# A change to a kernel

A Trainium2 kernel in raw Bass. Each change is traced through the code before it is run; then its result is given, and at the end why.

## The inputs

From the reference program:

~~~python
D_MODEL = 1024
BATCH = 1
SEQ = 256
DEPTH = 1
DEC_BATCH = 8
DEC_SEQ = 1
PAST_LEN = 2048
PAGE_SIZE = 128
CONV_CH = 384
CONV_WIDTH = 31
DIL_GROUPS = ((128, 1), (512, 4), (2048, 16))
DIL_HPG = 4
DIL_HEAD_DIM = 32
DIL_HEADS = 12
DIL_WIDTH = 384
MOBA_HEADS = 4
MOBA_HEAD_DIM = 64
MOBA_WIDTH = 256
MOBA_BLOCK = 256
MOBA_TOP_K = 3
MOBA_Q_CHUNK = 32
FF_HIDDEN = 4 * D_MODEL
N_BRANCH = 3
REL_BUCKETS = 32
REL_MAX_EXACT = 16
REL_MAX_DIST = 2048
N_ATT_HEADS = DIL_HEADS + MOBA_HEADS
NORM_EPS = 1e-6
IN_COLS = 2 * CONV_CH + 3 * DIL_WIDTH + 3 * MOBA_WIDTH + N_BRANCH * D_MODEL
kernel_name = 'gated_parallel_conv_dilated_moba_decoder_step'
F32 = jnp.float32
~~~

The reference program's inputs, by name, type and shape:

~~~text
x_prompt: float32 [1, 256, 1024]
x_sample: float32 [8, 1, 1024]
state_conv: float32 [1, 8, 30, 384]
state_dil_k0: float32 [1, 8, 128, 4, 32]
state_dil_v0: float32 [1, 8, 128, 4, 32]
state_dil_k1: float32 [1, 8, 512, 4, 32]
state_dil_v1: float32 [1, 8, 512, 4, 32]
state_dil_k2: float32 [1, 8, 2048, 4, 32]
state_dil_v2: float32 [1, 8, 2048, 4, 32]
cache_k: float32 [1, 160, 128, 4, 64]
cache_v: float32 [1, 160, 128, 4, 64]
page_table: int32 [8, 16]
rel_bias: float32 [32, 16]
norm_mix_g: float32 [1, 1024]
w_in: float32 [1, 1024, 5760]
b_gate: float32 [1, 3072]
conv_w: float32 [1, 31, 384]
conv_b: float32 [1, 384]
conv_ln_g: float32 [1, 384]
conv_ln_b: float32 [1, 384]
w_conv_out: float32 [1, 384, 1024]
dil_qn_g: float32 [1, 32]
dil_kn_g: float32 [1, 32]
w_dil_out: float32 [1, 128, 1024]
moba_qn_g: float32 [1, 64]
moba_kn_g: float32 [1, 64]
w_moba_out: float32 [1, 256, 1024]
w_out: float32 [1, 1024, 1024]
norm_ffn_g: float32 [1, 1024]
w_ff1: float32 [1, 1024, 4096]
w_ff2: float32 [1, 4096, 1024]
~~~

## The kernel

This version passes the check below. Parts that the changes do not touch are left out, as marked.

~~~python
from contextlib import ExitStack
import concourse.bass as bass
import numpy as np
from concourse import mybir
F32 = mybir.dt.float32
F32R = mybir.dt.float32r
I32 = mybir.dt.int32
U32 = mybir.dt.uint32
ALU = mybir.AluOpType
ACT = mybir.ActivationFunctionType
AX = mybir.AxisListType
P = 128
D = 1024
KD = D // P
SEQ, NS = 256, 8
T = SEQ + NS
C, KC, TAPS = 384, 3, 31
HALO = TAPS - 1
GROUPS = ((128, 1), (512, 4), (2048, 16))
NG, HPG, DH = 3, 4, 32
MH, ME, MW = 4, 64, 256
PAST, PAGE, BLOCK, TOPK = 2048, 128, 256, 3
NB = PAST // BLOCK
ROWS = 16
FF = 4 * D
FT = FF // P
BUCKETS, EXACT, MAXD = 32, 16, 2048
EPS = 1e-6
NEG = -1e30
TW = SEQ + P - 1
# ... lines 31 to 37 stand in the diff
Q_UNITS = [0, 1, 6, 7, 8]
QK = [0, 1, 2, 3, 6, 7, 8, 9, 10, 11]
BATCHES = [(0, 1), (2, 3), (4, 5, 6), (7, 8, 9)]
BATCH = [b for b, qs in enumerate(BATCHES) for _ in qs]
# ... lines 42 to 44 left out
for _k, _w in (("ident", P), ("eps", 1), ("sub8", 1), ("ones", P), ("sum32", DH), ("sum64", DH),
# ... lines 46 to 54 left out
for _k, _w in (("g_mix", KD), ("g_ffn", KD), ("b_gate", 3 * KD), ("conv_w", KC * TAPS), ("conv_b", KC),
# ... lines 56 to 64 left out
def shape_constants():
# ... lines 66 to 70 left out
    put("ident", np.eye(P))
# ... lines 72 to 87 left out
    for m in range(TW):
        d = 255 - m
        hot[bucket(d), OH_TOE + m] = 1.0
        for g, (w, dil) in enumerate(GROUPS):
            if d < 0 or d % dil or d > w:
# ... lines 93 to 98 left out
    for g, (w, dil) in enumerate(GROUPS):
        for i in range(P):
            hot[g * BUCKETS + bucket((P - i) * dil), OH_DIL + i] = 1.0
# ... lines 102 to 105 left out
def build_layer(nc, A, O):
    base = -(-nc.sbuf_base // 32) * 32
    room = nc.sbuf_usable_end - base
    scratch = nc.dram_tensor("bias_rows", [16, TW], F32).ap()
    with ExitStack() as ctx:
# ... lines 111 to 119 left out
            return t
        def sem(name):
            return ctx.enter_context(nc.semaphore(name))
        xT = sb("xT", [P, KD, T])
# ... lines 124 to 129 stand in the diff
        rawlo = [sb(f"rawlo{s}", [P, 3 * D], F32R, at=raw_at + s * 3 * D * 4) for s in range(3)]
        acts_at = place[0]
        acts = [sb(f"acts{k}", [P, KD, T], F32R) for k in range(2)]
        whi = [sb(f"whi{s}", [P, KD, P], F32R) for s in range(WR)]
# ... lines 134 to 141 left out
        uext = sb("uext", [P, KC, HALO + SEQ])
        usx = sb("usx", [P, KC, NS, TAPS])
# ... lines 144 to 150 left out
        scv = sb("scv", [NS * HALO // 2, 2, C], at=el_at + 2 * 640 * 4)
        unat = sb("unat", [HALO, C], at=el_at + 2048 * 4)
# ... lines 153 to 155 left out
        kv = [sb(f"kv{s}", [P, ROWS * MW]) for s in range(2)]
        kv.append(sb("kv2", [P, ROWS * MW], at=gates_at))
        stk = sb("stk", [P, NG, NS, P], at=gates_at + 4 * T * 4)
        stv = sb("stv", [P, NG, NS, P], at=kv_at)
        spread_at = place[0]
        stdc = sb("stdc", [3 * DH, 2, T])
        q2 = sb("q2", [2 * DH, 640], F32R)
# ... lines 163 to 167 left out
        tabm = sb("tabm", [P, 4 * MH + NG * HPG])
        bias = sb("bias", [P, 92])
        ptab = sb("ptab", [P, NS], I32)
        pidx = sb("pidx", [P, NS], I32)
        sm = sb("sm", [P, NS, ROWS * MH])
        sdp = sb("sd", [P, NG * 32 + DH - HPG])
        sd = sdp[:, 0:NG * 32]
        vo = sb("vo", [P, MW])
        vod = sb("vod", [P, MW])
        pnd = sb("pnd", [P, NG, NS])
        pnm = sb("pnm", [P, 2, NS])
        rnd = sb("rnd", [P, NG * NS, HPG])
# ... lines 180 to 193 left out
        t1 = sb("t1", [P, NG, 32])
# ... lines 195 to 204 left out
        ws = [[sb(f"ws{k}_{s}", [P, KD, P], F32R) for s in range(4)] for k in range(2)]
# ... lines 206 to 213 left out
        ps = ctx.enter_context(nc.psum_tensor("ps", [P, 8, 512], F32))
# ... lines 215 to 218 left out
        ident, ones = cst("ident"), cst("ones")
        ps_l = ps[:, 4:8, :].rearrange("p a b -> p (a b)")
        first_in, const_in, page_in, hot_in, small_in, state_in = (sem(n) for n in (
            "first_in", "const_in", "page_in", "hot_in", "small_in", "state_in"))
        unit_in = [sem(f"unit_in{u}") for u in range(3)]
        x_in = [sem(f"x_in{t}") for t in range(3)]
        w_in = [sem(f"w_in{s}") for s in range(3)]
        wo_in = [sem(f"wo_in{s}") for s in range(2)]
# ... lines 227 to 238 stand in the diff
        m_sum, inv_ready = sem("m_sum"), sem("inv_ready")
        z_done, z_evac = sem("z_done"), sem("z_evac")
        sq_ready, ms_done, std_done, qn_done = sem("sq_ready"), sem("ms_done"), sem("std_done"), sem("qn_done")
        rstd_done, expanded = sem("rstd_done"), sem("expanded")
        q2_clear, q2_hi, q_split, pick_ready = sem("q2_clear"), sem("q2_hi"), sem("q_split"), sem("pick_ready")
        nat_done, nat_evac = sem("nat_done"), sem("nat_evac")
        qb_done, prod_done, kred_done = sem("qb_done"), sem("prod_done"), sem("kred_done")
        padded, u_ready, conv_done, tap_ready = sem("padded"), sem("u_ready"), sem("conv_done"), sem("tap_ready")
        conv_step = [sem(f"conv_step{c}") for c in range(KC)]
        dve = sem("dve_step")
        new_prod, new_ready, new_dot, new_read = sem("new_prod"), sem("new_ready"), sem("new_dot"), sem("new_read")
        rows_placed, route_ready, route_dot, sel_ready, sel_turned, selT_ready, sel_spread, sel_read = (sem(n) for n in (
            "rows_placed", "route_ready", "route_dot", "sel_ready", "sel_turned", "selT_ready", "sel_spread", "sel_read"))
        mc_ready, mc_turned, dg_ready, max_spread, sub_ready, exp_done, sum_ready, den_dot, den_read = (
            sem(n) for n in ("mc_ready", "mc_turned", "dg_ready", "max_spread", "sub_ready", "exp_done",
                             "sum_ready", "den_dot", "den_read"))
        pvd_done, pvm_done, so_ready = sem("pvd_done"), sem("pvm_done"), sem("so_ready")
        vo_ready, vt_done, vod_ready, vd_turned, smz_clear = (sem(n) for n in (
            "vo_ready", "vt_done", "vod_ready", "vd_turned", "smz_clear"))
        mean_done, xc_ready, csq_ready, var_done, cstd, cy_ready, cyn, csg, cact_ready = (sem(n) for n in (
            "mean_done", "xc_ready", "csq_ready", "var_done", "cstd", "cy_ready", "cyn", "csg", "cact_ready"))
        score_done, l_read, l_ready, p_exp, p_ready, pt_done, pt_evac, o_done, o_evac = (sem(n) for n in (
            "score_done", "l_read", "l_ready", "p_exp", "p_ready", "pt_done", "pt_evac", "o_done", "o_evac"))
        gate_ready, br_done, br_read, m_ready = sem("gate_ready"), sem("br_done"), sem("br_read"), sem("m_ready")
        wo_done, x1_ready, x1_squared, x1_added, x1_summed, x1_std = (sem(n) for n in (
            "wo_done", "x1_ready", "x1_squared", "x1_added", "x1_summed", "x1_std"))
        h_hi, h_lo = sem("h_hi"), sem("h_lo")
        hi_ready, lo_ready, ff_done, bank_free = (sem(n) for n in (
            "hi_ready", "lo_ready", "ff_done", "bank_free"))
        ahi_ready, ra_ready, a_ready = sem("ahi_ready"), sem("ra_ready"), sem("a_ready")
        y_added, y_turned, y_evac = sem("y_added"), sem("y_turned"), sem("y_evac")
# ... lines 270 to 286 left out
        NAT = ([("q", U_MQ + t, 384 + P * t) for t in range(2)] + [("k", U_MK + t, 384 + P * t) for t in range(2)]
# ... lines 288 to 291 left out
        IT_SK, IT_V, ITEMS = NS, NS + 1, 2 * NS + 1
        SLOT = [0, 1, 2, 0, 1, 2, 0, 1] + [2] + [0, 1, 0, 1, 0, 1, 1, 0]
        kv_parts = [1] * 8 + [3] + [1] * 8
        kv_arrived = [16 * sum(kv_parts[k] for k in range(s + 1) if SLOT[k] == SLOT[s]) for s in range(ITEMS)]
        SPREAD_BANK = [4, 4, 5, 5] * 2 + [6, 4, 5, 6, 4, 5, 6, 4]
        SPREAD_WAITS = [0] * 4 + [2, 2, 4, 4] + [0, 6, 8, 9, 10, 11, 12, 13]
        NAT_AT = {3.5: (0, 1), 10: (2, 3), 11: (4,), 12: (5,), 15: (6, 7), 17: (8,), 18: (9,), 19: (10, 11),
# ... lines 299 to 317 stand in the diff
            if u < NU:
                part = raw3(u // 3, rawlo if low else raw)
            else:
# ... lines 321 to 336 left out
        def tap_buffer(k):
            return rx[:, 0:SEQ] if k % 3 == 2 else squ[:, k % 3, 0:SEQ]
# ... lines 339 to 348 left out
        def square(q):
            return rx[:, :] if q % 3 == 2 else squ[:, q % 3]
# ... lines 351 to 354 left out
        def load_bias(eng, b):
            w = SUB[b]
            rows = el[b % 2][:, :].rearrange("p (h g c) -> p h g c", g=4, c=w)
            for k, h in enumerate(HEADS[b]):
                src = bass.AP(scratch.tensor, h * TW + SEQ - w, [[1, P], [HPG * TW, 4], [1, w]])
                eng.dma_start(rows[:, k], src).then_inc(e_in[b % 2], 16)
        @block.sync
        def _(sp):
# ... lines 363 to 366 left out
            def load(c):
# ... lines 368 to 377 left out
                elif c < 15:
                    k = CHUNK_ORDER[c]
                    sp.dma_start(raw3(c), w_in_v[:, :, k * C:(k + 1) * C]).then_inc(w_in[c % 3], 16)
                elif c == BR0:
                    sp.dma_start(rawb(c), w_co).then_inc(w_in[c % 3], 16)
                elif c == BR1:
# ... lines 384 to 393 left out
            def copy_state(n):
                for g in (1, 2):
                    w = GROUPS[g][0]
                    for src, dst in ((state[g][0], state[g][2]), (state[g][1], state[g][3])):
                        a = src.rearrange("l n w h e -> (l n) (w h e)")[bass.ds(n, 1), P:w * P]
                        b = dst.rearrange("l n w h e -> (l n) (w h e)")[bass.ds(n, 1), 0:(w - 1) * P]
                        sp.dma_start(b, a).then_inc(copied, 16)
            for c in list(range(BR0)) + [BR1, BR0, WO0]:
                load(c)
                if c == 4:
# ... lines 404 to 409 stand in the diff
                        t0 = 0 if w > P else 1
                        for src, o in ((knat, O[f"dk{g}_p"]), (vnat, O[f"dv{g}_p"])):
                            sp.dma_start(o.rearrange("l b (t p) h e -> p (l b t) (h e)", p=P),
                                         src[:, t0:2, g * P:(g + 1) * P]).then_inc(stored, 16)
# ... lines 414 to 416 left out
                    for src, o in ((knat, O["k_p"]), (vnat, O["v_p"])):
                        sp.dma_start(o.rearrange("l b (t p) h e -> p (l b t) (h e)", p=P),
                                     src[:, :, 384:640]).then_inc(stored, 16)
# ... lines 420 to 422 left out
                if c == 11:
# ... lines 424 to 426 left out
                    sp.dma_start(o[:, HALO - 1, :], snat[:, 1280:1664]).then_inc(conv_stored, 16)
                    sp.dma_start(o[:, 0:HALO - 1, :],
                                 A["state_conv"].rearrange("l n t c -> (l n) t c")[:, 1:HALO, :]).then_inc(conv_stored, 16)
                    sp.wait_ge(stored, 16 * 16)
# ... lines 431 to 439 stand in the diff
                        sp.dma_start(stv[:, g], src[:, 0]).then_inc(sv_in, 16)
            load(NCH - 1)
            load(NCH - 2)
            def load_ff(i, s, second):
                if second:
                    c = i * 4 + s
                    src = w2_v[:, (s % 2) * 16:(s % 2) * 16 + 16, bass.ds(i * 256 + (s // 2) * P, P)]
                    sp.dma_start(fraw[s][:, :].rearrange("p (k n) -> p k n", n=P), src).then_inc(fw_in[s], 16)
                else:
                    src = w1_v[:, :, bass.ds(i * 1024 + s * 256, 256)]
                    sp.dma_start(fraw[s][:, :].rearrange("p (k n) -> p k n", n=256), src).then_inc(fw_in[s], 16)
            sp.wait_ge(br_done, KD)
            for s in range(4):
# ... lines 453 to 455 left out
                if s == 2:
                    for src, dst in ((state[0][0], state[0][2]), (state[0][1], state[0][3])):
                        a = src.rearrange("l n w h e -> (l n) (w h e)")[:, P:P * P]
# ... lines 459 to 469 left out
            def store_y(m):
                sp.wait_ge(y_evac, m + 1)
                sp.dma_start(yp[:, :, bass.ds(m * P, P)], ynat[:, bass.ds(m * 3, 2), :]).then_inc(y_stored, 16)
                sp.dma_start(ys[:, bass.ds(m * P, P)], ynat[0:NS, bass.ds(m * 3 + 2, 1), :].rearrange(
# ... lines 474 to 496 left out
        def _(pool):
# ... lines 498 to 503 left out
            for a in range(4):
                pool.dma_start(tabm[a * BUCKETS:(a + 1) * BUCKETS, a * MH:(a + 1) * MH],
                               A["rel_bias"][:, NG * HPG:]).then_inc(tab_in, 16)
# ... lines 507 to 515 stand in the diff
                n = s - IT_V
                if s == 2:
                    pool.wait_ge(x_turned, 5)
# ... lines 519 to 526 stand in the diff
                    pool.wait_ge(pvm_done, n - 1)
                elif n == 6:
# ... lines 529 to 543 stand in the diff
                                   ).then_inc(wlo_ready, 1)
            def new_products():
                pool.wait_ge(z_evac, U_B)
                pool.wait_ge(qn_done, len(QK))
# ... lines 548 to 550 left out
                a = pnd[:, :, :].rearrange("p g n -> p (g n)").unsqueeze(2).broadcast_to([P, NG * NS, HPG])
                b = cst("hmask").unsqueeze(1).broadcast_to([P, NG * NS, HPG])
# ... lines 553 to 556 left out
            def gate_sample():
                pool.wait_ge(z_evac, U_G)
                pool.tensor_tensor(usx[:, :, :, HALO], ca[:, :, SEQ:T], cb[:, :, SEQ:T], ALU.mult).then_inc(u_ready, 1)
            def gate_prompt(c):
                pool.tensor_tensor(uext[:, c, HALO:], ca[:, c, 0:SEQ], cb[:, c, 0:SEQ], ALU.mult).then_inc(u_ready, 1)
# ... lines 562 to 564 left out
                pool.tensor_tensor(ca[:, 2, 0:SEQ], ca[:, 2, 0:SEQ], tap_buffer(k), ALU.add).then_inc(conv_step[2], 1)
            for u in range(NU + KD):
                low(u)
                for k in ADD_AT.get(u, ()):
# ... lines 569 to 574 stand in the diff
                    pool.wait_ge(qb_done, 2 * NS)
                    pool.memset(smz[:, :, :], 0.0).then_inc(smz_clear, 1)
                if u == U_G + 3:
                    new_products()
                if u == U_G + 2:
                    gate_sample()
                    gate_prompt(0)
                if u == U_G + 3:
                    gate_prompt(1)
# ... lines 584 to 594 stand in the diff
                ins.then_inc(x_turned, 1)
                for t in range(2):
                    pe.wait_ge(x_in[t], 16)
                    for i in range(KD):
                        at = i % 2 * SEQ + t * P
                        ins = pe.transpose(ps[:, i // 2, at:at + P], xnat[:, t, i * P:(i + 1) * P], ident)
                        if t and i % 2:
                            ins.then_inc(x_turned, 1)
# ... lines 603 to 608 stand in the diff
                elif i == 5:
                    pe.wait_ge(x_out_dve, 3)
                elif i == 7:
                    pe.wait_ge(h_ready, 1)
                for t, n in ((2, NS), (0, P), (1, P)):
                    ins = pe.transpose(ps[:, H_BANK[i], t * P:t * P + n], xs[0:n, t, i * P:(i + 1) * P], ident[0:n, 0:n])
                ins.then_inc(h_turned, 1)
            def bias_tables():
# ... lines 617 to 621 left out
                pe.wait_ge(tab_in, 16 * (4 + NG))
# ... lines 623 to 625 left out
                pe.matmul(ps[:, 3, 64:64 + NG * HPG], hot[0:NG * BUCKETS, OH_DIL:OH_DIL + P],
                          tabm[0:NG * BUCKETS, 4 * MH:], start=True, stop=True)
# ... lines 628 to 645 left out
            def mean_square(b):
# ... lines 647 to 649 left out
                for i, q in enumerate(BATCHES[b]):
# ... lines 651 to 654 left out
            def expand(q):
# ... lines 656 to 660 left out
                elif i == 0 and b:
# ... lines 662 to 666 left out
            def natural(i):
                kind, u, _ = NAT[i]
                bank = 2 + i % 2
                if i in (2, 3):
                    pe.wait_ge(bias_copied, 2)
                elif i > 3 and NAT[i - 2][0] == "q":
                    pe.wait_ge(q_split, sum(x[0] == "q" for x in NAT[:i - 1]))
                elif i > 3:
# ... lines 675 to 677 left out
                elif kind == "v":
                    pe.wait_ge(z_evac, u + 1)
                if kind in "kv":
                    for t in range(2):
                        pe.transpose(ps[:, bank, t * P:(t + 1) * P], qkv[:, u, t * P:(t + 1) * P], ident)
                if kind in "qkv":
                    ins = pe.transpose(ps[0:NS, bank, 256:384], qkv[:, u, SEQ:T], ident)
                elif kind == "s":
                    pe.wait_ge(state_in, 16)
                    for t in range(2):
                        ins = pe.transpose(ps[:, bank, t * 120:(t + 1) * 120], scv[:, t, u * P:(u + 1) * P],
                                           ident[0:120, 0:120])
                else:
                    pe.wait_ge(u_ready, u + 2)
                    pe.transpose(ps[0:HALO, bank, 0:P], uext[:, u, SEQ:SEQ + HALO], ident)
                    ins = pe.transpose(ps[0:NS, bank, 256:384], usx[:, u, :, HALO], ident)
                ins.then_inc(nat_done, 1)
            def spread_query(n):
# ... lines 696 to 703 left out
                pe.matmul(spread_bank(n), sel, q2[:, lo:hi], start=True, stop=True).then_inc(qb_done, 1)
# ... lines 705 to 716 left out
            def turn_selection():
                pe.wait_ge(sel_ready, 1)
                pe.transpose(ps[0:NB, 3, 392:424], selb[:, :], ident[0:32, 0:32]).then_inc(sel_turned, 1)
# ... lines 720 to 722 left out
            def turn_max():
                pe.wait_ge(sel_read, 1)
                pe.wait_ge(mc_ready, 2)
                pe.transpose(ps[0:64, 3, 256:384], mc[:, :], ident).then_inc(mc_turned, 1)
# ... lines 727 to 729 left out
            def denominators():
                pe.wait_ge(sum_ready, 2)
                pe.wait_ge(cstd, 1)
                pe.matmul(ps[:, 2, 0:64], ones, ssum[:, :], start=True, stop=True).then_inc(den_dot, 1)
# ... lines 734 to 740 stand in the diff
                            n = 4 * half + j
                            ins = pe.matmul(ps[j * DH:(j + 1) * DH, 5, half * P:(half + 1) * P],
                                            sdp[:, g * 32 + 4 * n:g * 32 + 4 * n + DH], stv[:, g, n],
# ... lines 744 to 750 stand in the diff
                ins.then_inc(vd_turned, 1)
            def values_moba(n):
                it = IT_V + n
                if n == 0:
                    pe.wait_ge(exp_done, 4)
                elif n == 4:
                    pe.wait_ge(vo_ready, 1)
                pe.wait_ge(kv_in[SLOT[it]], kv_arrived[it])
                vv = kv[SLOT[it]][:, :].rearrange("p (r c) -> p r c", c=MW)
# ... lines 760 to 770 left out
            def conv_mean():
                pe.wait_ge(conv_done, 1)
                for c in range(KC):
                    pe.wait_ge(conv_step[c], TAPS)
# ... lines 775 to 782 left out
            def scores(b):
                if b == 0:
                    pe.wait_ge(mc_ready, 2)
                    pe.wait_ge(conv_done, 1)
                    pe.wait_ge(qn_done, len(QK))
# ... lines 788 to 795 stand in the diff
                    for k, h in enumerate(HEADS[b]):
                        r = slice(h * DH, (h + 1) * DH)
                        pe.matmul(out[:, k, g], qkv[r, U_DQ + g, qs], qkv[r, U_DK + g, 0:w], start=True, stop=True)
                for k, h in enumerate(HEADS[b]):
                    r = slice(h % 2 * ME, (h % 2 + 1) * ME)
                    ins = pe.matmul(out[:, k, 3], qkv[r, U_MQ + h // 2, qs], qkv[r, U_MK + h // 2, 0:w], start=True, stop=True)
# ... lines 802 to 811 stand in the diff
                        ins.then_inc(pt_done, 1)
            def values_prompt(t):
                pe.wait_ge(pt_evac, 12 if t else 4)
# ... lines 815 to 818 left out
                steps = [(g, k) for g in range(NG) for k in range(t + 1)]
                for i, (g, k) in enumerate(steps):
# ... lines 821 to 831 left out
            def branches(i):
                if i == 0:
                    pe.wait_ge(so_ready, 2)
                    pe.wait_ge(o_evac, 2)
# ... lines 836 to 853 left out
                exact(ps[:, 6 + i % 2, 0:T], NU + i, None if i else m_ready).then_inc(wo_done, 1)
            def sum_x1():
                pe.wait_ge(x1_added, KD - 2)
# ... lines 857 to 866 stand in the diff
                if at in MEAN_AT:
                    mean_square(MEAN_AT[at])
                for i in NAT_AT.get(at, ()):
# ... lines 870 to 886 left out
                if at in TURN_AT:
                    turn_probs(TURN_AT[at])
                if at in SCORES_AT:
                    scores(SCORES_AT[at])
                if at in VALUES_AT:
                    values_prompt(VALUES_AT[at])
                if at in SUM_AT:
                    if SUM_AT[at] == 4:
                        turn_sums(0)
                    values_moba(SUM_AT[at])
                if at == DIL_AT:
                    values_dilated()
                if at == TURN_DIL_AT:
                    turn_dilated()
                if at == TURN_SUM_AT:
                    turn_sums(1)
                if at == MEAN_CONV_AT:
                    conv_mean()
                if at == VAR_CONV_AT:
                    conv_var()
                if at == DEN_AT:
# ... lines 908 to 917 left out
            def product(bank, s, rhs, first, last):
                for k in range(KD):
                    for a, b in ((0, 0), (0, 1), (1, 0)):
                        ins = pe.matmul(ps[:, bank, 0:T], ws[a][s][:, k], rhs[b][k],
# ... lines 922 to 932 left out
            def turn_output(i, m):
                pe.wait_ge(y_added, i * 2 + m + 3)
                for t, n in ((0, P), (1, P), (2, NS)):
                    ins = pe.transpose(ps[0:n, 6 + m, t * P:(t + 1) * P], yT[:, m, t * P:t * P + n], ident)
# ... lines 937 to 957 left out
        def _(sc):
# ... lines 959 to 962 left out
            for k, t in enumerate((2, 0, 1)):
# ... lines 964 to 975 left out
            def x_out(b):
                sc.wait_ge(x_turned, b + 2)
                sc.copy(xT[:, 2 * b:2 * b + 2, 0:SEQ], ps[:, b, :].rearrange("p (a c) -> p a c", a=2)
                        ).then_inc(x_out_act, 1)
            def high(u):
                c = u // 3 if u < NU else WO0 + (u - NU) // 3
                if c == 0:
                    sc.wait_ge(unit_in[u], 16)
                elif c > WO0:
                    sc.wait_ge(wo_in[c - WO0 - 1], 16)
                else:
                    sc.wait_ge(w_in[c % 3], arrived[c])
                if WR <= u < NU + WR:
                    sc.wait_ge(z_done, u - WR + 1)
                elif u >= NU + WR:
                    sc.wait_ge(wo_done, u - NU - WR + 1)
# ... lines 992 to 999 stand in the diff
                "(s q) c -> q s c", s=2)).then_inc(state_in, 16)
            for u in range(1, WR):
                high(u)
            def take(j):
# ... lines 1004 to 1018 left out
                if j == U_G:
                    sc.wait_ge(rows_out, 16)
                if j == U_G + KD:
                    sc.wait_ge(kred_done, 6)
                if j == U_G + KD + 4:
                    sc.wait_ge(kred_done, NS + 1)
                if j < 15:
                    sc.copy(qkv[:, j], z).then_inc(z_evac, 1)
                elif j < U_A:
                    sc.activation(cb[:, j - U_B], z, ACT.Sigmoid).then_inc(z_evac, 1)
                elif j < U_G:
# ... lines 1030 to 1038 left out
            def natural_out(i):
                kind, u, col = NAT[i]
                bank = 2 + i % 2
                sc.wait_ge(nat_done, i + 1)
                if i == 0:
                    sc.wait_ge(q2_clear, 1)
                    sc.wait_ge(const_in, 16)
                    sc.copy(pickq[:, :], cst("pickq", 2 * DH)).then_inc(pick_ready, 1)
                if kind == "q":
                    sc.copy(q2[0:NS, col:col + P], ps[0:NS, bank, 256:384]).then_inc(q2_hi, 1)
                    return
                if kind in "kv":
                    dst = knat if kind == "k" else vnat
                    sc.copy(dst[:, :, col:col + P], ps[:, bank, 0:256].rearrange("p (t c) -> p t c", t=2))
                if kind == "u":
                    sc.copy(unat[:, col:col + P], ps[0:HALO, bank, 0:P])
                if kind == "s":
                    sc.copy(usx[:, u, :, 0:HALO], ps[:, bank, 0:240].rearrange("p (n t) -> p n t", n=NS)
                            ).then_inc(nat_evac, 1)
                else:
                    off = {"k": 0, "v": 640, "u": 1280}[kind] + col
                    sc.copy(snat[:, off:off + P], ps[0:NS, bank, 256:384]).then_inc(nat_evac, 1)
            def place_rows():
                sc.wait_ge(qn_done, len(QK))
                sc.copy(ps[:, 7, 0:64], bias[:, 0:64])
                sc.copy(ps[:, 7, 64:64 + KC * TAPS], param[:, POFF["conv_w"][0]:POFF["conv_w"][1]]).then_inc(rows_placed, 1)
# ... lines 1065 to 1077 left out
            def dilated_out():
                sc.wait_ge(pvd_done, 1)
                sc.copy(vod[:, :], ps[:, 5, 0:256]).then_inc(vod_ready, 1)
# ... lines 1081 to 1093 left out
            def tap(k):
                w = param[:, POFF["conv_w"][0] + 2 * TAPS + k:POFF["conv_w"][0] + 2 * TAPS + k + 1]
                src = uext[:, 2, k:k + SEQ]
                if k == 0:
                    sc.wait_ge(u_ready, KC + 1)
                    sc.wait_ge(padded, 1)
                    sc.activation(ca[:, 2, 0:SEQ], src, ACT.Identity, bias=par("conv_b", 2), scale=w).then_inc(conv_step[2], 1)
# ... lines 1101 to 1103 left out
                sc.activation(tap_buffer(k), src, ACT.Copy, scale=w).then_inc(tap_ready, 1)
# ... lines 1105 to 1115 left out
            def probs_out(b):
                for k in range(4):
                    sc.wait_ge(pt_done, 4 * b + k + 1)
                    sc.copy(el[b % 2][:, k * 512:(k + 1) * 512], ps[:, 4 + k, :]).then_inc(pt_evac, 1)
            def outputs_out(t):
                sc.wait_ge(o_done, t + 1)
                sc.copy(oT[:, :, t * P:(t + 1) * P], ps[:, 4, 0:3 * P].rearrange("p (a c) -> p a c", c=P)[:, :, ::-1]
                        ).then_inc(o_evac, 1)
            for j in range(NU):
# ... lines 1125 to 1127 left out
                if j + WR < NU:
                    high(j + WR)
                if j + 0.5 in MEAN_AT:
                    deviation(MEAN_AT[j + 0.5])
                for at in (j, j + 0.5):
# ... lines 1133 to 1136 left out
                    if at in EXP_AT:
                        prompt_exp(EXP_AT[at])
                    if at in SCALE_AT:
                        prompt_scale(SCALE_AT[at])
                    if at in TURN_AT:
                        probs_out(TURN_AT[at])
                    if at in VALUES_AT:
                        outputs_out(VALUES_AT[at])
                    if at == PLACE_AT:
                        place_rows()
                    if at == WARM_EXP_AT:
# ... lines 1148 to 1152 left out
                    if SUM_AT.get(at) in (3, 7):
                        sums_out(SUM_AT[at] // 4)
                    if at == DIL_AT:
                        dilated_out()
                    if at == MEAN_CONV_AT:
                        conv_square()
                    if at == VAR_CONV_AT:
                        conv_deviation()
                    if at == AFFINE_AT:
# ... lines 1162 to 1166 left out
            for i in range(KD):
                sc.activation(gv[:, :, i], gv[:, :, i], ACT.Sigmoid).then_inc(gate_ready, 1)
                if 1 <= i <= WR:
                    high(NU + i - 1)
# ... lines 1171 to 1185 left out
            for i in range(KD):
# ... lines 1187 to 1190 left out
                else:
                    if i >= 3:
                        sc.wait_ge(x1_added, i - 2)
                    sc.activation(squ[:, i % 2], xT[:, i], ACT.Square).then_inc(x1_squared, 1)
                if i < KD - WR:
                    high(NU + i + WR)
# ... lines 1197 to 1215 left out
            def rows_back(i, m):
                sc.wait_ge(y_turned, i * 2 + m + 1)
                sc.copy(ynat[:, bass.ds(i * 6 + m * 3, 2), :], ps[:, 6 + m, 0:256].rearrange("p (t c) -> p t c", t=2))
                sc.copy(ynat[0:NS, bass.ds(i * 6 + m * 3 + 2, 1), :], ps[0:NS, 6 + m:7 + m, 256:384]).then_inc(y_evac, 1)
# ... lines 1220 to 1234 left out
        @block.vector
        def _(v):
            steps = [0]
            def step(ins):
# ... lines 1239 to 1244 stand in the diff
            v.wait_ge(first_in, 16)
            v.tensor_scalar(pidx[:, :], ptab[:, :], float(PAGE // ROWS), cst("sub8"), ALU.mult, ALU.add
                            ).then_inc(idx_ready, 1)
            for k, t in enumerate((2, 0, 1)):
# ... lines 1249 to 1252 left out
            for b in (2, 3):
                v.wait_ge(x_turned, b + 2)
                v.tensor_copy(xT[:, 2 * b:2 * b + 2, 0:SEQ], ps[:, b, :].rearrange("p (a c) -> p a c", a=2)
                              ).then_inc(x_out_dve, 1)
# ... lines 1257 to 1274 left out
            def query_low(i):
                _, u, col = NAT[i]
                v.wait_ge(q2_hi, Q_UNITS.index(u) + 1)
                v.tensor_tensor(q2[DH:DH + NS, col:col + P], ps[0:NS, 2 + i % 2, 256:384],
                                q2[0:NS, col:col + P].bitcast(F32), ALU.subtract).then_inc(q_split, 1)
            def score_cache(n):
                k = kv[SLOT[n]][:, :].rearrange("p (r c) -> p r c", c=MW)
                v.wait_ge(kv_in[SLOT[n]], kv_arrived[n])
                v.wait_ge(qb_done, n // 2 * 2 + 2)
                q = spread_bank(n).unsqueeze(1).broadcast_to([P, ROWS, MW])
                v.tensor_tensor(k, k, q, ALU.mult).then_inc(prod_done, 1)
            def sum_heads(n):
                v.wait_ge(prod_done, n + 1)
# ... lines 1288 to 1294 stand in the diff
                                    spread_bank(NS + n).rearrange("p (g c) -> p g c", g=NG), ALU.mult
                                    ).then_inc(prod_done, 1)
                if hi == NS:
                    v.wait_ge(prod_done, 2 * NS)
                    v.tensor_reduce(ps[:, 5, 0:96], stk[:, :, :, :].rearrange("p g n (h e) -> p (g n h) e", e=DH), AX.X,
                                    ALU.add).then_inc(kred_done, 1)
            def taps(lo, hi):
                w = param[:, POFF["conv_w"][0]:POFF["conv_w"][1]].rearrange("p (c k) -> p c k", c=KC)
                for k in range(lo, hi):
                    for c in range(2):
                        src, acc = uext[:, c, k:k + SEQ], taps_at(c)
                        if k == 0:
                            v.wait_ge(u_ready, KC + 1)
                            v.wait_ge(padded, 1)
                            v.wait_ge(nat_evac, N_U)
                            v.tensor_scalar(acc, src, w[:, c, 0:1], par("conv_b", c), ALU.mult, ALU.add
                                            ).then_inc(conv_step[c], 1)
                        else:
                            v.wait_ge(conv_step[c], k)
                            v.scalar_tensor_tensor(ca[:, c, 0:SEQ] if k == TAPS - 1 else acc, src, w[:, c, k:k + 1], acc,
                                                   ALU.mult, ALU.add).then_inc(conv_step[c], 1)
            def sample_taps():
# ... lines 1317 to 1319 left out
                w = ps[:, 7, 64:64 + KC * TAPS].rearrange("p (c k) -> p c k", c=KC)
                for c in range(KC):
                    step(v.tensor_tensor(usx[:, c], usx[:, c], w[:, c:c + 1, :].broadcast_to([P, NS, TAPS]), ALU.mult))
# ... lines 1323 to 1330 left out
            def new_rows():
                v.wait_ge(new_dot, 1)
                v.wait_ge(bias_copied, 2)
                for g in range(4):
                    cols = slice(g * 32, g * 32 + 32)
                    v.scalar_tensor_tensor(nh(ln[:, cols]), nh(ps[:, 3, 256 + g * 32:288 + g * 32]), s_d if g < NG else s_m,
                                           rows_n(76 + 4 * g, 4), ALU.mult, ALU.add).then_inc(new_read, 1)
            def route_sums():
                v.wait_ge(kred_done, NS)
# ... lines 1340 to 1345 left out
            def state_logits():
                v.wait_ge(kred_done, NS + 1)
                for g in range(NG):
# ... lines 1349 to 1352 left out
                v.tensor_reduce(mc[:, 0:32], sd.rearrange("p (g m) -> p m g", g=NG), AX.X, ALU.max
                                ).then_inc(mc_ready, 1)
                step(v.tensor_reduce(lmax[:, :], ln[:, 0:96].rearrange("p (g m) -> p m g", g=NG), AX.X, ALU.max))
# ... lines 1356 to 1377 left out
            def spread_maxima():
# ... lines 1379 to 1381 left out
                v.tensor_tensor(dg[:, :], ident[0:64, 0:64], mm.broadcast_to([64, 64]), ALU.mult).then_inc(dg_ready, 1)
            def subtract_maxima():
# ... lines 1384 to 1387 left out
                gd = top_m[:, 0:32].unsqueeze(1).broadcast_to([P, NG, 32])
                v3 = sd.rearrange("p (g m) -> p g m", g=NG)
# ... lines 1390 to 1393 left out
                v3 = ln[:, 0:96].rearrange("p (g m) -> p g m", g=NG)
                v.tensor_tensor(v3, v3, gd, ALU.subtract).then_inc(sub_ready, 1)
                v.tensor_tensor(ln[:, 96:128], ln[:, 96:128], top_m[:, 32:64], ALU.subtract).then_inc(sub_ready, 1)
            def sample_sums():
                v.wait_ge(exp_done, 4)
                v.tensor_reduce(ssum[:, 0:32], sd.rearrange("p (g m) -> p m g", g=NG), AX.X, ALU.add
# ... lines 1400 to 1404 left out
                step(v.tensor_reduce(lmax[:, :], ln[:, 0:96].rearrange("p (g m) -> p m g", g=NG), AX.X, ALU.add))
# ... lines 1406 to 1411 left out
            def outputs_dilated():
                v.wait_ge(vd_turned, 1)
                vd = qkv[:, U_DV:U_DV + 3, SEQ:T].unsqueeze(3).broadcast_to([P, NG, NS, HPG])
                t1v = t1[:, :, :].rearrange("p g (n h) -> p g n h", h=HPG)
                step(v.tensor_tensor(t1v, ln[:, 0:96].rearrange("p (g n h) -> p g n h", g=NG, h=HPG), vd, ALU.mult))
# ... lines 1417 to 1433 left out
            def conv_center():
                v.wait_ge(conv_step[2], TAPS)
# ... lines 1436 to 1447 left out
            def prompt_logits(b):
# ... lines 1449 to 1453 left out
                v.scalar_tensor_tensor(e[:, :, 3 * w:], z[:, :, 3 * w:], s_m, e[:, :, 3 * w:], ALU.mult, ALU.add
                                       ).then_inc(l_read, 1)
                v.wait_ge(l_read, b + 1)
# ... lines 1457 to 1459 left out
            def prompt_probs(b):
                v.wait_ge(p_exp, PARTS[b + 1])
                v.reciprocal(pinv[:, PARTS[b]:PARTS[b + 1]], psum_[:, PARTS[b]:PARTS[b + 1]]).then_inc(inv_ready, 1)
# ... lines 1463 to 1506 left out
            state_logits()
            sample_taps()
            spread_maxima()
# ... lines 1510 to 1526 stand in the diff
            outputs_dilated()
            outputs_moba()
            conv_swish()
# ... lines 1530 to 1559 left out
            for i in range(KD):
# ... lines 1561 to 1564 left out
                if i >= 2:
# ... lines 1566 to 1568 left out
                    v.tensor_tensor(rx[:, :], rx[:, :], squ[:, (i - 1) % 2], ALU.add).then_inc(x1_added, 1)
# ... lines 1570 to 1579 left out
            def hidden_split(i, u, ahead):
# ... lines 1581 to 1586 left out
                v.tensor_copy(as_[0][:, bass.ds(t, 1)], ra[:, u % 2:u % 2 + 1]).then_inc(ahi_ready, 1)
                v.wait_ge(ahi_ready, i * 8 + u + 1)
                v.tensor_tensor(as_[1][:, bass.ds(t, 1)], ra[:, u % 2:u % 2 + 1], as_[0][:, bass.ds(t, 1)].bitcast(F32),
# ... lines 1590 to 1597 left out
            def add_residual(i, m):
                v.wait_ge(ff_done, i * 8 + 4 * m + 40)
                v.tensor_tensor(yT[:, m:m + 1], xT[:, bass.ds(i * 2 + m, 1)], ps[:, 4 + m:5 + m, 0:T], ALU.add
# ... lines 1601 to 1614 left out
_OUTS = [("y_prompt", (1, SEQ, D)), ("y_sample", (NS, 1, D)), ("conv_p", (1, 1, HALO, C)), ("conv_s", (1, NS, HALO, C))] \
    + [(f"d{x}{g}_p", (1, 1, min(GROUPS[g][0], SEQ), HPG, DH)) for g in range(NG) for x in "kv"] \
    + [(f"d{x}{g}_s", (1, NS, GROUPS[g][0], HPG, DH)) for g in range(NG) for x in "kv"] \
    + [("k_p", (1, 1, SEQ, MH, ME)), ("v_p", (1, 1, SEQ, MH, ME)), ("k_s", (1, NS, 1, MH, ME)), ("v_s", (1, NS, 1, MH, ME))]
def kernel(**inputs):
# ... lines 1620 to 1625 left out
    a["param"] = np.concatenate(
        [cols(inputs["norm_mix_g"], KD), cols(inputs["norm_ffn_g"], KD), cols(inputs["b_gate"], 3 * KD),
         np.asarray(inputs["conv_w"])[0].reshape(TAPS, KC, P).transpose(2, 1, 0).reshape(P, KC * TAPS),
         cols(inputs["conv_b"], KC), cols(inputs["conv_ln_g"], KC), cols(inputs["conv_ln_b"], KC)]
        + [np.tile(np.asarray(inputs[n])[0], r)[:, None] for n, r in
           (("dil_qn_g", 4), ("dil_kn_g", 4), ("moba_qn_g", 2), ("moba_kn_g", 2))], axis=1)
    a["page_rows"] = np.ascontiguousarray(np.repeat(np.asarray(inputs["page_table"]).T, PAGE // ROWS, axis=0))
# ... lines 1633 to 1641 left out
    return tuple(r.results[0][f"out_{n}"] for n, _ in _OUTS)
~~~

## The check

Each version is built for the chip and then run in the instruction-level simulator with its race detector on. The run must end, and the outputs must be finite and agree with the reference within bounds. A version can fail by a data race, a semaphore race, a deadlock, NaN or inf, wrong values, a read of memory that it has not written, or a refusal by the build. The simulator fills memory that was never written with NaN and refuses most reads of bytes that still belong to an earlier tile.

## Change 1, to the kernel above

~~~diff
--- before.py
+++ after.py
@@ -31,7 +31,7 @@
 CHUNK_ORDER = [5, 6, 2, 3, 4, 1, 0] + list(range(7, 15))
 UNITS = [3 * c + k for c in CHUNK_ORDER for k in range(3)]
 WR = 3
-WARM = 4
+WARM = (10, 4, 1)
 H_BANK = [4, 5, 6, 7, 1, 2, 3, 4]
 U_MQ, U_MK, U_MV, U_DQ, U_DK, U_DV, U_B, U_A, U_G = 0, 2, 4, 6, 9, 12, 15, 18, 21
 NU = len(UNITS)
@@ -124,6 +124,7 @@
         const = sb("const", [P, NCONST])
         param = sb("param", [P, NPARAM])
         squ = sb("squ", [P, 2, T])
+        idle = squ[:, 0, 0:P]
         rx = sb("rx", [P, T])
         raw_at = place[0]
         raw = [sb(f"raw{s}", [P, 3 * D]) for s in range(3)]
@@ -227,12 +228,12 @@
         kv_in = [sem(f"kv_in{s}") for s in range(3)]
         e_in = [sem(f"e_in{s}") for s in range(2)]
         fw_in = [sem(f"fw_in{s}") for s in range(4)]
-        rows_out, sv_in = sem("rows_out"), sem("sv_in")
+        rows_out, sk_in, sv_in = sem("rows_out"), sem("sk_in"), sem("sv_in")
         tab_clear, tab_in = sem("tab_clear"), sem("tab_in")
         stored, conv_stored, copied, y_stored = sem("stored"), sem("conv_stored"), sem("copied"), sem("y_stored")
         x_squared, x_std, x_scaled, h_turned, h_ready = (sem(n) for n in (
             "x_squared", "x_std", "x_scaled", "h_turned", "h_ready"))
-        x_turned, x_out_dve, x_out_act = sem("x_turned"), sem("x_out_dve"), sem("x_out_act")
+        x_turned, x_out_dve, x_out_act, idle_clear = (sem(n) for n in ("x_turned", "x_out_dve", "x_out_act", "idle_clear"))
         rows_made, bias_made, bias_copied = sem("rows_made"), sem("bias_made"), sem("bias_copied")
         idx_ready = sem("idx_ready")
         whi_ready, wlo_ready, hin_hi, m_hi = sem("whi_ready"), sem("wlo_ready"), sem("hin_hi"), sem("m_hi")
@@ -299,19 +300,19 @@
                   20: (12,), 21: (13, 14), 21.5: (15, 16), 22: (17,), 22.5: (18,), 23: (19,), 25: (20,)}
         SPREAD_AT = {4: (0, 1, 2, 3), 13: (4, 5), 17: (6, 7), 26: (8, 9, 10), 28: (11, 12, 13), 29: (14, 15)}
         NEW_AT, ROUTE_AT, TURN_SEL_AT, SPREAD_SEL_AT, TURN_MAX_AT, SPREAD_MAX_AT, EXPS_AT = 24, 27, 27.5, 28, 30.5, 31, 31.5
-        PLACE_AT, WARM_EXP_AT, AFFINE_AT = 22, 26, 43.5
-        SCORES_AT = {31.5: 0, 33: 1, 35.5: 2}
-        EXP_AT = {32.5: 0, 34: 1, 37: 2}
-        SCALE_AT = {33.5: 0, 35.5: 1, 37.5: 2}
-        TURN_AT = {34: 0, 37: 1, 38.5: 2}
-        VALUES_AT = {35: 0, 39.5: 1}
-        SUM_AT = {32.5: 0, 33.5: 1, 34.5: 2, 36: 3, 37.5: 4, 38: 5, 40: 6, 41: 7}
-        DIL_AT, TURN_DIL_AT, TURN_SUM_AT = 39, 41.5, 42.5
-        MEAN_CONV_AT, VAR_CONV_AT, DEN_AT = 40.5, 42, 43
+        PLACE_AT, WARM_EXP_AT, AFFINE_AT = 22, 26, 42.5
+        SCORES_AT = {31.5: 0, 33: 1, 38: 2}
+        EXP_AT = {32.5: 0, 33.5: 1, 39.5: 2}
+        SCALE_AT = {33: 0, 35: 1, 40: 2}
+        TURN_AT = {34.5: 0, 37: 1, 41: 2}
+        VALUES_AT = {35.5: 0, 42: 1}
+        SUM_AT = {32.5: 0, 33.5: 1, 35: 2, 36.5: 3, 37.5: 4, 39: 5, 42.5: 6, 43: 7}
+        DIL_AT, TURN_DIL_AT, TURN_SUM_AT = 40.5, 42, 44
+        MEAN_CONV_AT, VAR_CONV_AT, DEN_AT = 39.5, 41.5, 43.5
         TAP_AT = {23 + k / 2: k for k in range(TAPS)}
         ADD_AT = {26 + k: tuple(x for x in (2 * k, 2 * k + 1) if 0 < x < TAPS) for k in range((TAPS + 1) // 2)}
-        KV_AT = {2: 0, 3: 1, 5: 2, 10: 3, 13: 4, 16: 5, 18: 6, 21: 7, 23: 8, 25: 9, 28: 10, 34: 11, 35: 12, 36: 13, 38: 14,
-                 40: 15, 41: 16}
+        KV_AT = {2: 0, 3: 1, 5: 2, 10: 3, 13: 4, 16: 5, 18: 6, 21: 7, 25: 9, 28: 10, 35: 11, 36: 12, 37: 13, 38: 14,
+                 41: 15, 43: 16}
         s_d, s_m = DH ** -0.5, ME ** -0.5
         state = [(A[f"state_dil_k{g}"], A[f"state_dil_v{g}"], O[f"dk{g}_s"], O[f"dv{g}_s"]) for g in range(3)]
         def raw_unit(u, low=False):
@@ -404,6 +405,11 @@
                     sp.wait_ge(rows_made, 1)
                     sp.dma_start(scratch, trow[:, :]).then_inc(rows_out, 16)
                     sp.wait_ge(rows_out, 16)
+                if c == 9:
+                    sp.wait_ge(kred_done, 6)
+                    for g, (w, dil) in enumerate(GROUPS):
+                        src = state[g][0].rearrange("l n (i d) h e -> i d (l n) (h e)", d=dil)
+                        sp.dma_start(stk[:, g], src[:, 0]).then_inc(sk_in, 16)
                 if c == 10:
                     sp.wait_ge(nat_evac, N_V)
                     for g, (w, _) in enumerate(GROUPS):
@@ -431,9 +437,10 @@
                     load_bias(sp, 0)
                     sp.wait_ge(conv_stored, 16 * 3)
                     load_bias(sp, 1)
-                if c == 14:
+                if c == 13:
                     sp.wait_ge(o_done, 1)
                     load_bias(sp, 2)
+                if c == 14:
                     sp.wait_ge(pvm_done, 5)
                     for g, (w, dil) in enumerate(GROUPS):
                         src = state[g][1].rearrange("l n (i d) h e -> i d (l n) (h e)", d=dil)
@@ -507,9 +514,6 @@
             for g in range(NG):
                 pool.dma_start(tabm[g * BUCKETS:(g + 1) * BUCKETS, 4 * MH + g * HPG:4 * MH + (g + 1) * HPG],
                                A["rel_bias"][:, g * HPG:(g + 1) * HPG]).then_inc(tab_in, 16)
-            pool.memset(uext[:, :, 0:HALO], 0.0).then_inc(padded, 1)
-            pool.memset(sdp[:, NG * 32:], 0.0).then_inc(padded, 1)
-            pool.memset(q2[:, :].bitcast(F32), 0.0).then_inc(q2_clear, 1)
             pool.wait_ge(idx_ready, 1)
             pages = [A[k].rearrange("l n (c r) h e -> (l n c) (r h e)", r=ROWS) for k in ("cache_k", "cache_v")]
             def load_kv(s):
@@ -519,8 +523,6 @@
                     pool.wait_ge(x_scaled, 3)
                 elif 3 <= s < NS:
                     pool.wait_ge(kred_done, s - 2)
-                elif s == IT_SK:
-                    pool.wait_ge(kred_done, 6)
                 elif n in (0, 1):
                     pool.wait_ge(kred_done, 7 + n)
                 elif n in (2, 3, 4, 5):
@@ -529,15 +531,10 @@
                     pool.wait_ge(pvm_done, 6)
                 elif n == 7:
                     pool.wait_ge(pvd_done, 1)
-                if s == IT_SK:
-                    for g, (w, dil) in enumerate(GROUPS):
-                        src = state[g][0].rearrange("l n (i d) h e -> i d (l n) (h e)", d=dil)
-                        pool.dma_start(stk[:, g], src[:, 0]).then_inc(kv_in[SLOT[s]], 16)
-                else:
-                    n = s if s < IT_SK else s - IT_V
-                    pool.indirect_dma_start(kv[SLOT[s]][:, :], None, pages[s >= IT_V],
-                                            bass.IndirectOffsetOnAxis(ap=pidx[:, n:n + 1], axis=0)
-                                            ).then_inc(kv_in[SLOT[s]], 16)
+                n = s if s < IT_SK else s - IT_V
+                pool.indirect_dma_start(kv[SLOT[s]][:, :], None, pages[s >= IT_V],
+                                        bass.IndirectOffsetOnAxis(ap=pidx[:, n:n + 1], axis=0)
+                                        ).then_inc(kv_in[SLOT[s]], 16)
             def low(u):
                 pool.wait_ge(whi_ready, u + 1)
                 pool.tensor_tensor(raw_unit(u, True), raw_unit(u), whi[u % WR][:, :, :].bitcast(F32), ALU.subtract
@@ -569,6 +566,9 @@
                     add_tap(k)
                 if u == 0:
                     pool.dma_start(hot[:, :], A["hot"]).then_inc(hot_in, 16)
+                    pool.memset(uext[:, :, 0:HALO], 0.0).then_inc(padded, 1)
+                    pool.memset(sdp[:, NG * 32:], 0.0).then_inc(padded, 1)
+                    pool.memset(q2[:, :].bitcast(F32), 0.0).then_inc(q2_clear, 1)
                 if u in KV_AT:
                     load_kv(KV_AT[u])
                 if u == 32:
@@ -584,11 +584,11 @@
                     gate_prompt(2)
         @block.tensor
         def _(pe):
-            def warm():
+            def warm(bank, n):
+                for _ in range(n):
+                    pe.matmul(ps[:, bank, 0:P], idle, idle, start=True, stop=True)
+            def turn_x():
                 pe.wait_ge(first_in, 16)
-                for _ in range(WARM):
-                    pe.matmul(ps[:, KD - 1, 0:P], ident, ident, start=True, stop=True)
-            def turn_x():
                 pe.wait_ge(x_in[2], 16)
                 for i in range(KD):
                     ins = pe.transpose(ps[:, 4, i * NS:(i + 1) * NS], xnat[0:NS, 2, i * P:(i + 1) * P], ident[0:NS, 0:NS])
@@ -603,6 +603,7 @@
             def turn_h(i):
                 if i == 0:
                     pe.wait_ge(x_out_dve, 1)
+                    pe.wait_ge(x_out_act, 1)
                     pe.wait_ge(x_scaled, 3)
                 elif i == 4:
                     pe.wait_ge(x_out_act, 2)
@@ -734,7 +735,7 @@
             def values_dilated():
                 pe.wait_ge(sv_in, 16 * NG)
                 pe.wait_ge(padded, 2)
-                pe.wait_ge(pt_evac, 12)
+                pe.wait_ge(l_read, 3)
                 for half in range(2):
                     for g in range(NG):
                         for j in range(4):
@@ -744,7 +745,7 @@
                                             start=g == 0, stop=g == NG - 1, tile_position=(0, j * DH))
                 ins.then_inc(pvd_done, 1)
             def turn_dilated():
-                pe.wait_ge(vod_ready, 1)
+                pe.wait_ge(pt_evac, 12)
                 for half in range(2):
                     ins = pe.matmul(ps[:, 6, 16 * half:16 * half + 16], vod[:, half * P:(half + 1) * P], cst("pick16"),
                                     start=True, stop=True)
@@ -788,8 +789,7 @@
                 elif b == 1:
                     pe.wait_ge(l_read, 1)
                 else:
-                    pe.wait_ge(pt_evac, 4)
-                    pe.wait_ge(o_evac, 1)
+                    pe.wait_ge(pt_evac, 8)
                 w, qs = SUB[b], slice(P if b else 0, SEQ if b else P)
                 out = ps_l.rearrange("p (h g c) -> p h g c", g=4, c=w)
                 for g in range(NG):
@@ -802,10 +802,12 @@
                 ins.then_inc(score_done, 1)
             def turn_probs(b):
                 pe.wait_ge(p_ready, PARTS[b + 1])
-                if b < 2:
-                    pe.wait_ge(l_read, b + 2)
+                if b == 1:
+                    pe.wait_ge(o_evac, 1)
+                elif b == 0:
+                    pe.wait_ge(l_read, 2)
                 else:
-                    pe.wait_ge(pt_evac, 8)
+                    pe.wait_ge(vod_ready, 1)
                 for c in range(16):
                     ins = pe.transpose(ps[:, 4 + c // 4, c % 4 * P:(c % 4 + 1) * P], el[b % 2][:, c * P:(c + 1) * P], ident)
                     if c % 4 == 3:
@@ -857,10 +859,14 @@
                 pe.matmul(ps[:, 0, 0:T], ones, rx[:, :], start=True, stop=False)
                 pe.wait_ge(x1_squared, KD)
                 pe.matmul(ps[:, 0, 0:T], ones, squ[:, (KD - 1) % 2], start=False, stop=True).then_inc(x1_summed, 1)
-            warm()
+            pe.wait_ge(idle_clear, 1)
+            warm(KD - 1, WARM[0])
             turn_x()
+            warm(KD - 1, WARM[1])
             for i in range(KD):
                 turn_h(i)
+                if i in (2, 5):
+                    warm(0, WARM[2])
             def extras(at):
                 for q in EXPAND_AT.get(at, ()):
                     expand(q)
@@ -992,8 +998,9 @@
                 sc.copy(whi[u % WR][:, :, :], raw_unit(u)).then_inc(whi_ready, 1)
             x_out(0)
             x_out(1)
-            high(0)
             for i in range(KD):
+                if i == 2:
+                    high(0)
                 sc.wait_ge(h_turned, i + 1)
                 sc.activation(acts[0][:, i], ps[:, H_BANK[i], 0:T], ACT.Copy, scale=par("g_mix", i)).then_inc(hin_hi, 1)
             sc.dma_start(scv[:, :, :], A["state_conv"].rearrange("l n t c -> (l n t) c").rearrange(
@@ -1239,6 +1246,7 @@
                 steps[0] += 1
                 ins.then_inc(dve, 1)
                 v.wait_ge(dve, steps[0])
+            v.memset(idle, 0.0).then_inc(idle_clear, 1)
             v.wait_ge(x_turned, 1)
             v.tensor_copy(xT[:, :, SEQ:T], ps[:, 4, 0:KD * NS].rearrange("p (i n) -> p i n", n=NS)).then_inc(x_out_dve, 1)
             v.wait_ge(page_in, 16)
@@ -1288,7 +1296,7 @@
                 v.tensor_reduce(sm[:, n], kv[SLOT[n]][:, :].rearrange("p (a e) -> p a e", e=ME), AX.X, ALU.add
                                 ).then_inc(kred_done, 1)
             def score_state(lo, hi):
-                v.wait_ge(kv_in[SLOT[IT_SK]], kv_arrived[IT_SK])
+                v.wait_ge(sk_in, 16 * NG)
                 for n in range(lo, hi):
                     v.wait_ge(qb_done, NS + n + 1)
                     v.tensor_tensor(stk[:, :, n], stk[:, :, n],
@@ -1510,17 +1518,16 @@
             taps(0, 1)
             subtract_maxima()
             prompt_logits(0)
-            taps(1, 3)
+            taps(1, 6)
+            prompt_probs(0)
             prompt_logits(1)
-            prompt_probs(0)
             sample_sums()
-            taps(3, 13)
+            taps(6, 8)
             prompt_probs(1)
-            taps(13, 23)
+            taps(8, 28)
             prompt_logits(2)
-            taps(23, 25)
+            taps(28, TAPS)
             prompt_probs(2)
-            taps(25, TAPS)
             conv_center()
             conv_scale()
             sample_denominators()
~~~

### Trace

1. Hunks in order.
- `WARM` becomes `(10, 4, 1)`.
- `idle = squ[:, 0, 0:P]` is a view and takes no space.
- Semaphores `sk_in` and `idle_clear` are added.
- The timetables for scores, exp, scale, turn, values, sums, dilated and conv move. KV item 8 leaves `KV_AT`.
- SP loads `stk` at c == 9. `load_bias(sp, 2)` moves from c == 14 to c == 13.
- Three Pool memsets move to u == 0, and the Pool `stk` load goes.
- PE warm matmuls read `idle` into banks 7 and 0, and `turn_h(0)` gains a wait on `x_out_act`.
- `values_dilated`, `turn_dilated`, `scores(2)` and `turn_probs` change waits (banks 4 to 7).
- ScalarE's `high(0)` moves to i == 2.
- VectorE gains a memset of `idle`, `score_state` waits on `sk_in`, and taps, logits and probs are reordered.

2. Warm matmuls. Who writes `idle` first? `v.memset(idle, 0.0).then_inc(idle_clear, 1)`, and PE waits 1 before `warm`. The ten matmuls go to bank 7, columns 0:128; nobody reads them, and `turn_h(3)` overwrites bank 7 later on PE. Both operands are [128,128] fp32 in SBUF, which is legal. `turn_x` keeps `first_in` for `ident`.

3. `warm(0, 1)` follows `turn_h(2)` and `turn_h(5)`. Bank 0 held x until `x_out(0)` copied it. The added `pe.wait_ge(x_out_act, 1)` in `turn_h(0)` covers that copy. `H_BANK` never names 0, so no other reader is in flight. Later writers of `squ` (squares, tap buffers) come after z units, which PE issues after the warm matmuls and which reach them through semaphores. The early ScalarE lines 964 to 975 are left out, so their scratch buffer is not seen.

4. `high(0)` in the loop. `whi_ready` still counts 0, 1, 2 in order, because `high(1)` follows the loop. Pool's `low(0)` waits 1. Nothing printed in `turn_h` 0..2 needs `low(0)`, so it only starts later.

5. Moved memsets. `q2` is first written after `sc.wait_ge(q2_clear, 1)`. Tap readers wait `padded` 1 and `values_dilated` waits `padded` 2. The memsets are still issued in the same order, after `low(0)`, which needs only step 4. KV loads begin at u = 2.

6. `stk` on SP. It covers gates_at+4224 to +16512, over `kv2` (gates_at to +16384). `kv2` serves items 2 and 5; `sum_heads(5)` makes `kred_done` 6, and SP waits for 6. Earlier residents are read before PE makes the products' query banks, hence before that count. ScalarE writes gate units into the `stk` part only after `kred_done` NS+1 = 9, which `score_state`'s final reduce raises. Closed for memory.

7. Counts. `sk_in` gets 3 × 16 = 48 and the wait is `16 * NG` = 48, so every DMA has landed. Slot 2 items are 2, 5, 8; items 9 to 16 use slots 0 and 1, so no printed wait uses the slot 2 total that now stays short. The shape [128, 8, 128] is the same as the `stv` load on SP.

8. Could SP's wait at c == 9 deadlock? Chunks through 9 feed units 0..29. `score_cache(5)` needs `qb_done` 6 (spread 4,5 at 13) and KV item 5 (Pool u = 16). Both come before unit 30. ScalarE already required `kred_done` 6 at j = 29. No cycle.

9. PE order now: scores0 31.5, scores1 33, turn0 34.5, values0 35.5, turn1 37, scores2 38, dilated 40.5, turn2 41, values1 then turn_dilated 42. Banks 4 to 7:
- turn0 waits `l_read` 2, so `prompt_logits(1)` has read.
- values0 writes bank 4 after `pt_evac` 4.
- turn1 waits `o_evac` 1, which follows `pt_evac` 4 on ScalarE, so all four banks are free.
- scores2 waits `pt_evac` 8.
- `values_dilated` writes bank 5 after `l_read` 3.
- turn2 waits `vod_ready` 1, so bank 5 is copied out; `l_read` 3 was already seen by PE.
- values1 and `turn_dilated` (bank 6) wait `pt_evac` 12. The dropped `vod_ready` wait is already satisfied in turn2, earlier on PE.
The Trainium skill's PSUM page makes any same-bank pair of engines a collision; each handover above has its wait.

10. `el[0]`: `load_bias(2)` still waits `o_done` 1 (values0 at 35.5). At c == 13 it holds back `load(14)`, units 42 to 44, while 35.5 needs nothing from chunk 14. `stv` still waits `pvm_done` 5, the end of slot 0's n = 4. n = 7 waits `pvd_done`.

11. KV trips: n = 2 at u = 35 waits `pvm_done` 1 (PE 32.5); n = 5 at 38 waits 4 (PE 36.5); n = 6 at 41 waits 6 (PE 39); n = 7 at 43 waits `pvd_done` (40.5). PE uses them at 35, 39, 42.5 and 43. For u = 43, `high(43)` runs at ScalarE j = 40. No cycle.

12. The tight place is 39.5. PE `conv_mean` waits `conv_step[c]` 31 for every c. Chain 2: `ADD_AT` puts tap 30 at Pool u = 41. Can Pool reach it while PE stands at 39.5? `low(41)` needs `high(41)`, issued by ScalarE at j = 38 with `z_done` 39, already met. Tap 30 is at ScalarE 38. Pool's add precedes its KV load at 41, and that load's `pvm_done` 6 came at PE 39. Chains 0 and 1 finish in `taps(28, TAPS)` after `prompt_logits(2)`, whose scores PE issued at 38. Met.

13. ScalarE at 39.5 runs EXP2, then `conv_square`, which needs `conv_center`. VectorE does `prompt_probs(2)` first, needing `p_exp` from EXP2, issued before `conv_square` on ScalarE. `conv_center` gets PE's mean. SCALE2 at 40, dilated_out 40.5, probs_out 41 and deviation 41.5 then follow in the same order as PE's 40.5, 41, 41.5. `conv_scale` gets its deviation at 41.5 and feeds affine at 42.5. `sample_denominators` waits for 43.5, with no need of it earlier on PE or ScalarE in printed lines.

14. Earlier VectorE order: probs0 after `taps(1, 6)` needs EXP0 at 32.5; ScalarE's SCALE0 at 33 needs probs0; EXP1 at 33.5 needs logits1, from scores1 at 33. probs1 needs EXP1. Tap ranges 1-6, 6-8, 8-28, 28-31, with `taps(0, 1)` before them, cover all taps once.

15. Could `turn_sums(1)`, now after `denominators`, meet the VectorE read of bank 2? Its bank is left out. `taps` waits `nat_evac` N_U at k = 0, which hints the accumulators sit in a natural bank, but that is not shown. No printed line puts the turned sums in bank 2, so this stays an open place and not a finding.

16. No printed line fails. The riskiest new access is turn2 overwriting bank 5 after `values_dilated`, closed by `pe.wait_ge(vod_ready, 1)`; the riskiest wait is `conv_mean` at 39.5, closed by `high(41)` at j = 38. The forecast is a pass, with residual risk of a bank race or deadlock in unseen lines.

Verdict before the run: it passes the check (chance of passing: 80 in 100).

### Result

The version passed the check. It also gave the right result on a Trainium2 chip.

## Why change 1 passed

A near version deadlocked:

~~~text
DeadlockException: Deadlock detected!
simulate(): machine quiescent with 47 timeline(s) still parked — deadlock:
  core 0 I-230: parked on SemWait { wait: SyncWait { sync_type: semaphore, id: 154, ant_name: Some("z_done"), wait_mode: sem_ge_imm, wait_value: Some(42), wait_reg: None }, receive_overhead_ns: 0 }
  core 0 I-2406: parked on SemWait { wait: SyncWait { sync_type: semaphore, id: 223, ant_name: Some("pt_evac"), wait_mode: sem_ge_imm, wait_value: Some(12), wait_reg: None }, receive_overhead_ns: 29 }
[cut]
~~~

From that version to this one:

~~~diff
--- before.py
+++ after.py
@@ -736,5 +736,5 @@
                 pe.wait_ge(sv_in, 16 * NG)
                 pe.wait_ge(padded, 2)
-                pe.wait_ge(pt_evac, 12)
+                pe.wait_ge(l_read, 3)
                 for half in range(2):
                     for g in range(NG):
@@ -746,5 +746,5 @@
                 ins.then_inc(pvd_done, 1)
             def turn_dilated():
-                pe.wait_ge(vod_ready, 1)
+                pe.wait_ge(pt_evac, 12)
                 for half in range(2):
                     ins = pe.matmul(ps[:, 6, 16 * half:16 * half + 16], vod[:, half * P:(half + 1) * P], cst("pick16"),
@@ -805,6 +805,8 @@
                 if b == 1:
                     pe.wait_ge(o_evac, 1)
+                elif b == 0:
+                    pe.wait_ge(l_read, 2)
                 else:
-                    pe.wait_ge(l_read, b // 2 + 2)
+                    pe.wait_ge(vod_ready, 1)
                 for c in range(16):
                     ins = pe.transpose(ps[:, 4 + c // 4, c % 4 * P:(c % 4 + 1) * P], el[b % 2][:, c * P:(c + 1) * P], ident)
~~~

The easiest place to break was the new order on PE: `DIL_AT` is 40.5 and `TURN_AT` has `41: 2`, so `values_dilated` now stands before `turn_probs(2)`.

`pt_evac` rises by 4 per batch in `probs_out`, each rise after `pt_done` from `turn_probs`. Before 41 it can reach 8. The near version kept `pe.wait_ge(pt_evac, 12)` in `values_dilated`, so PE waited for work that stood behind that wait on PE itself. Its message fits: one instruction is parked on `pt_evac` 12, another on `z_done` 42, the count that unit 41 raises, which PE issues after 40.5. The message names no engine; PE for the `pt_evac` wait is read from the code.

This version waits `l_read` 3 there: `scores(2)` at 38 has been read out by `prompt_logits(2)`, so bank 5 is free. Bank 5 is then handed on in turn. `dilated_out` copies it at 40.5, and `turn_probs(2)` waits `vod_ready` 1 before writing banks 4 to 7. `turn_dilated` takes the `pt_evac` 12 wait, at 42, after batch 2 has been turned, before it writes bank 6.

The deciding rule comes from the code: an in-order wait cannot be met by later work on its own engine. The PSUM page adds that two engines on one bank and quadrant at the same time collide, and `turn_probs(2)` would also overwrite what `dilated_out` has yet to copy; `vod_ready` is needed for both. Only the first wait fixed, without `vod_ready`: not run.

The trace in hindsight. The forecast was right. Step 9 decided it: it lists PE's order, sets `values_dilated` at 40.5 before turn2 at 41, and matches banks 4 to 7 with `l_read` 3, `vod_ready` 1 and `pt_evac` 12. It did not say that a `pt_evac` 12 wait at 40.5 would have hung.

Step 9's wording "any same-bank pair of engines" is wider than the PSUM page, which speaks of one bank and quadrant at the same time.

Step 6 rests partly on the gate layout, which is left out. Step 3 rests partly on unseen early ScalarE lines, and step 15 on unseen bank choices; the pass reports no race there in the simulator, and the chip gave the right result.

To carry over. When a timetable moves one block ahead of another on the same in-order engine, recount every semaphore value the moved block waits for, using what earlier work alone can raise. Then give the block now behind it a wait for the shared PSUM bank's reader.
